# A change to a kernel

A Trainium2 kernel in Tile. Each change is traced through the code before it is run; then its result is given, and at the end why.

## The inputs

From the reference program:

~~~python
D_MODEL = 1024
BATCH = 1
SEQ = 1024
DEPTH = 1
MEM_LEN = 256
HEAD_DIM = 64
Q_BLOCK = 128
EPS = 1e-6
SB_HEADS = 8
SB_WIDTH = SB_HEADS * HEAD_DIM
DIL_CONFIG = ((128, 1), (512, 4), (2048, 16))
N_DIL_GROUPS = 3
DIL_HEADS_PER_GROUP = 4
DIL_HEADS = N_DIL_GROUPS * DIL_HEADS_PER_GROUP
DIL_WIDTH = DIL_HEADS * HEAD_DIM
DIL_OUT_WIDTH = DIL_HEADS_PER_GROUP * HEAD_DIM
DIL_STREAM_KEYS = 128
ALIBI_MAX_BIAS = 8.0
MEM_HEADS = 4
MEM_HEAD_DIM = 128
MEM_WIDTH = MEM_HEADS * MEM_HEAD_DIM
N_BRANCHES = 3
IN_WIDTH = 3 * SB_WIDTH + 3 * DIL_WIDTH + MEM_WIDTH
IN_SPLITS = (SB_WIDTH, 2 * SB_WIDTH, 3 * SB_WIDTH,
             3 * SB_WIDTH + DIL_WIDTH, 3 * SB_WIDTH + 2 * DIL_WIDTH, 3 * SB_WIDTH + 3 * DIL_WIDTH)
PEER_HEADS = 8
PEER_KEYS = 128
PEER_EXPERTS = PEER_KEYS * PEER_KEYS
PEER_TOPK = 16
PEER_QDIM = 256
PEER_HALF = PEER_QDIM // 2
PEER_CHUNK = 128
kernel_name = 'hybrid_sb_dilated_mem_peer_block'
_drawn_inputs = setup_inputs
def setup_inputs(seed: int = 0) -> dict:
    key = jax.random.key(seed)
    ks = jax.random.split(key, 24)
    D = D_MODEL
    def nrm(k, shape, scale):
        return jax.random.normal(k, shape, jnp.float32) * scale
    def gain(k, n):
        return 1.0 + 0.02 * jax.random.normal(k, (DEPTH, n), jnp.float32)
    return {
        'x': nrm(ks[0], (BATCH, SEQ, D), 1.0),
        'mem': nrm(ks[1], (BATCH, MEM_LEN, D), 1.0),
        'g_mix': gain(ks[2], D),
        'g_mem': gain(ks[3], D),
        'w_in': nrm(ks[4], (DEPTH, D, IN_WIDTH), D ** -0.5),
        'w_mem_kv': nrm(ks[5], (DEPTH, D, 2 * MEM_WIDTH), D ** -0.5),
        'g_q_dil': gain(ks[6], HEAD_DIM),
        'g_k_dil': gain(ks[7], HEAD_DIM),
        'g_q_mem': gain(ks[8], MEM_HEAD_DIM),
        'g_k_mem': gain(ks[9], MEM_HEAD_DIM),
        'w_o_sb': nrm(ks[10], (DEPTH, SB_WIDTH, D), SB_WIDTH ** -0.5),
        'w_o_dil': nrm(ks[11], (DEPTH, DIL_OUT_WIDTH, D), DIL_OUT_WIDTH ** -0.5),
        'w_o_mem': nrm(ks[12], (DEPTH, MEM_WIDTH, D), MEM_WIDTH ** -0.5),
        'w_gate': nrm(ks[13], (DEPTH, D, N_BRANCHES * D), D ** -0.5),
        'b_gate': nrm(ks[14], (DEPTH, N_BRANCHES * D), 0.02),
        'w_out': nrm(ks[15], (DEPTH, D, D), D ** -0.5),
        'g_ffn': gain(ks[16], D),
        'w_peer_q': nrm(ks[17], (DEPTH, D, PEER_HEADS * PEER_QDIM), D ** -0.5),
        'peer_subkeys': nrm(ks[18], (DEPTH, PEER_HEADS, 2, PEER_KEYS, PEER_HALF), PEER_HALF ** -0.5),
        'peer_u': nrm(ks[19], (DEPTH, PEER_EXPERTS, D), D ** -0.5),
        'peer_v': nrm(ks[20], (DEPTH, PEER_EXPERTS, D), (PEER_HEADS * PEER_TOPK) ** -0.5),
    }
def setup_inputs(seed=0):
    import zlib
    import numpy as np
    out = dict(_drawn_inputs(seed))
    spreads = {}
    factors = {'g_mix': 5.316,
     'g_mem': 8.0,
     'g_q_dil': 8.0,
     'g_k_dil': 8.0,
     'g_q_mem': 8.0,
     'g_k_mem': 8.0,
     'b_gate': 8.0,
     'g_ffn': 42.388}
    for name, (base, spread) in spreads.items():
        noise = np.random.default_rng([zlib.crc32(name.encode()), seed]).standard_normal(out[name].shape)
        drawn = base * np.exp(spread * noise) if base else spread * noise
        out[name] = __import__('jax').numpy.asarray(drawn.astype(out[name].dtype))
    for name, factor in factors.items():
        out[name] = (out[name] * factor).astype(out[name].dtype)
    return out
~~~

## The kernel

This version passes the check below. Parts that the changes do not touch are left out, as marked.

~~~python
from contextlib import ExitStack
import concourse.bass as bass
import concourse.tile as tile
from concourse import mybir
from concourse._compat import with_exitstack
F32 = mybir.dt.float32
BF = mybir.dt.bfloat16
I32 = mybir.dt.int32
U32 = mybir.dt.uint32
AF = mybir.ActivationFunctionType
OP = mybir.AluOpType
AX = mybir.AxisListType.X
PSUM = bass.MemoryType.PSUM
DRAM = bass.MemoryType.DRAM
D = 1024
T = 1024
NT = T // 128
KD = D // 128
MEM = 256
EPS = 1e-6
HUGE = 1e30
SLOPES = [2.0 ** (-8.0 * (i + 1) / 12.0) for i in range(12)]
DIL = ((1, 1), (4, 4), (16, 7))
NB_SB = 12
F32R = mybir.dt.float32r
MANUAL = dict(engines={mybir.EngineType.Activation})
GROUPS = (2, 3, 3)
DENSE = (4, 6)
ND = len(DENSE)
PAUSE = 4
LAG = 1
RUN = 22
BW = 295.0, 360.0
SLOW = 1.38, 1.1
TOKEN_NS, TOKEN_BYTES = 700.0, 128 * 8192 + 3 * 8192.0
LEAST = 3000.0
SPLIT = (0,)
AHEAD = 2
UP, VP = 5, 6
GMAX = max(GROUPS)
NMAX = GMAX * 128
SUB = 2
NS = SUB * 128
QB = 8
SETS = {AF.Exp: "natural_log_exp_and_others", AF.Ln: "natural_log_exp_and_others",
        AF.Gelu: "gelu_and_others", AF.Tanh: "gelu_and_others"}
class Pipe:
    def __init__(self):
        self.items = []
    def tick(self):
        for it in list(self.items):
            f = it.pop(0)
            if f is not None:
                f()
            if not it:
                self.items.remove(it)
    def push(self, *parts):
        self.items.append(list(parts))
# ... lines 59 to 62 left out
def block_kernel(ctx: ExitStack, tc: tile.TileContext, io):
    nc = tc.nc
    pool = lambda name, bufs, **kw: ctx.enter_context(tc.tile_pool(name=name, bufs=bufs, **kw))
    gat = pool("gat", 1)
    gw = pool("gw", 2)
    sc = pool("sc", 2)
    keep = pool("keep", 4)
    tk = pool("tk", 1)
    gm = pool("gm", 2)
    ps = pool("ps", 5, space=PSUM)
    pg = pool("pg", 1, space=PSUM)
# ... lines 74 to 80 left out
    const = pool("const", 1)
    wp = pool("wp", 4)
    wide = pool("wide", 2)
    big = pool("big", 3)
    act = pool("act", 1)
    kvp = pool("kvp", 1)
    tmp = pool("tmp", 2)
    small = pool("small", 2)
    TD = ND * 128
# ... lines 90 to 93 left out
        return ps.tile([128, 512], F32, name="bank")
# ... lines 95 to 103 left out
    def actf(out, in_, f, **kw):
        s = SETS.get(f)
        if s and table[0] != s:
            nc.scalar.preload_act_table_set(s)
            table[0] = s
        nc.scalar.activation(out, in_, f, **kw)
    nc.gpsimd.iota(iota, pattern=[[1, 128]], base=0, channel_multiplier=0,
                   allow_small_or_imprecise_dtypes=True)
    dmat = tmp.tile([128, 2, NS], F32, name="S", bufs=1)[:, 0, :128]
    nc.gpsimd.iota(dmat, pattern=[[1, 4], [4, 32]], base=0, channel_multiplier=0,
                   allow_small_or_imprecise_dtypes=True)
    rows = keep.tile([128, 4], F32, bufs=1)
# ... lines 116 to 119 left out
    nc.vector.tensor_copy(rows[:, 0:2], rint)
    nc.vector.tensor_scalar(rows[:, 1:2], rows[:, 1:2], 4.0, None, op0=OP.mult)
    nc.vector.tensor_add(rows[:, 2:3], rows[:, 0:1], rows[:, 1:2])
    nc.vector.tensor_scalar(dmat, dmat, rows[:, 2:3], None, op0=OP.subtract)
    ident = keep.tile([128, 128], F32, bufs=1)
    nc.vector.tensor_scalar(ident, dmat, 0.0, None, op0=OP.is_equal)
    diagneg = const.tile([128, 128], F32)
    nc.vector.tensor_scalar(diagneg, dmat, 0.0, -HUGE, op0=OP.is_le, op1=OP.mult)
    ntri = const.tile([128, 128], F32)
    nc.vector.tensor_scalar(ntri, dmat, 0.0, -1.0, op0=OP.is_le, op1=OP.mult)
    eps = const.tile([128, 1], F32)
    nc.vector.memset(eps, EPS)
    none = const.tile([128, 1], F32)
    nc.vector.memset(none, -1.0)
    nones = none.to_broadcast([128, 128])
    ones = const.tile([128, 128], F32)
    nc.vector.memset(ones, 1.0)
    ones64 = const.tile([128, 128], F32)
# ... lines 138 to 140 left out
    pj = tmp.tile([96, 32], I32, name="onm")
    nc.gpsimd.iota(pj, pattern=[[-1, 32]], base=0, channel_multiplier=1)
    nc.vector.tensor_scalar(pj, pj, 31, None, op0=OP.bitwise_and)
    onehot = const.tile([96, 32], BF)
# ... lines 145 to 148 left out
    nc.vector.tensor_scalar(rows[:, 3:4], rows[:, 0:1], 8.0, None, op0=OP.mult)
    for j in range(QB):
        nc.vector.tensor_scalar(spread[:, j, :], iota[:, :32], rows[:, 3:4], float(j), op0=OP.subtract,
                                op1=OP.is_equal)
    gofs, gwid, gnum, o = [], [], [], 0
    for dil, nb in DIL:
        gofs.append(o)
        gwid.append(128 if dil == 1 else 32)
        gnum.append(nb + 1 if dil == 1 else min(NT, nb + GMAX))
        o += gnum[-1] * gwid[-1]
    EW = max(o, 2 * NS, 2 * MEM)
    gaps = const.tile([128, o], F32)
    def gap_tables():
        d32 = tmp.tile([128, 32], F32, name="on")
        nc.vector.tensor_scalar(d32, iota[:, :32], 4.0, rows[:, 1:2], op0=OP.mult, op1=OP.subtract)
        for (dil, nb), o, w, num in zip(DIL, gofs, gwid, gnum):
            diff = dmat if dil == 1 else d32
            for bd in range(num):
                c = o + (num - 1 - bd) * w
                t = gaps[:, c:c + w]
                bad = tmp.tile([128, 128], F32, name="on")[:, :w]
                b2 = tmp.tile([128, 128], F32, name="onm")[:, :w]
                nc.vector.tensor_scalar(t, diff, -1.0, 128.0 * bd, op0=OP.mult, op1=OP.add)
                nc.vector.tensor_scalar(bad, t, 0.0, HUGE, op0=OP.is_lt, op1=OP.mult)
                nc.vector.tensor_scalar(b2, t, float(128 * dil), HUGE, op0=OP.is_gt, op1=OP.mult)
                nc.vector.tensor_max(bad, bad, b2)
                if dil > 4:
                    gi = small.tile([128, 32], I32, name="gi")
                    nc.vector.tensor_copy(gi, t)
                    nc.vector.tensor_scalar(gi, gi, dil - 1, None, op0=OP.bitwise_and)
                    nc.vector.tensor_scalar(b2, gi, 0.0, HUGE, op0=OP.not_equal, op1=OP.mult)
                    nc.vector.tensor_max(bad, bad, b2)
                nc.vector.tensor_max(t, t, bad)
    vecs = const.tile([128, io["vecs"].shape[1]], F32)
    nc.scalar.dma_start(vecs, io["vecs"])
    g_mix, g_mem = vecs[:, 0:8], vecs[:, 8:16]
    b_gate = vecs[:, 16:40]
    gq_dil, gk_dil = vecs[:, 40:41], vecs[:, 41:42]
    gq_mem, gk_mem = vecs[:, 42:43], vecs[:, 43:44]
    hb = const.tile([128, 24], F32)
    nc.vector.tensor_scalar(hb, b_gate, 0.5, None, op0=OP.mult)
    gs = const.tile([128, 2], F32)
# ... lines 191 to 199 stand in the diff
    c_dv = dram.tile([2, 128, NT, 128], F32, name="c_dv")
    c_dvc = dram.tile([4, T // 4, 4, 128], F32, name="c_dvc")
    c_mem = dram.tile([128, 2048], F32, name="c_mem")
    xres = dram.tile([NT, 128, D], F32, name="xres")
    b3d = dram.tile([NT, 4, 3, 32, D], BF, name="b3d")
    h2d = dram.tile([ND, 128, KD, 128], F32, name="h2d")
    gd = dram.tile([TD // 32, 128, 128, 32], F32, name="gd")
    def count(ap):
        n = 4.0
        for d in ap.shape:
            n *= d
        moved[0] += n
    def load(out, src):
        count(out)
        nc.sync.dma_start(out, src)
    BR = ((0, 4), (4, 2), (6, 4))
    def weight_order(gidx):
        split = gidx in SPLIT
        every = slice(0, 8)
        if gidx == 0:
            for h in range(8):
                yield "w_kv", h, every, split and h < 4
        for p in range(4):
            for x in range(3):
                yield "w_in", 4 * x + p, every, split and x < 2
        for pp in range(2):
            for g in range(3):
                for x in range(3):
# ... lines 228 to 236 stand in the diff
        for hp in range(16):
            yield "w_pq", hp, every, split
    def halves(hi, lo, src):
        actf(hi, src, AF.Copy)
        nc.vector.tensor_sub(lo, src, hi)
        return hi, lo
    def row_buffer(kind):
        return gat.tile([128, D], F32, name=kind, bufs=UP if kind == "u" else VP)
    def spare():
        return row_buffer("u").bitcast(F32R), row_buffer("v").bitcast(F32R)
    class Weights:
        def __init__(self, gidx):
            self.order = weight_order(gidx)
            self.ready = []
            self.ahead = 1 if gidx == 0 else 2
        def prepare(self):
            e = next(self.order, None)
            if e is None:
                return
            key, i, ks, split = e
# ... lines 257 to 259 left out
            if split:
                w = halves(*(x.rearrange("p (k c) -> p k c", k=8) for x in spare()), w)
            self.ready.append((key, i, w))
        def __call__(self, key, i):
# ... lines 264 to 268 left out
            k, j, w = self.ready.pop(0)
            assert (k, j) == (key, i), (k, j, key, i)
            return w
    def rstd_rows(ssq, n, dim):
        y = tmp.tile([128, NMAX], F32, name="rs")
        a = tmp.tile([128, NMAX], F32, name="sq")
# ... lines 275 to 278 left out
        nc.vector.scalar_tensor_tensor(a[:, :n], a[:, :n], -0.5, ssq, op0=OP.mult, op1=OP.mult)
        nc.vector.scalar_tensor_tensor(y[:, :n], a[:, :n], 1.5, y[:, :n], op0=OP.add, op1=OP.mult)
        return y
    def norm_T(xT, n, gain, out):
        p = bank()
        for k in range(KD):
            sq = tmp.tile([128, NMAX], F32, name="sq")
            actf(sq[:, :n], xT[:, k, :n], AF.Square)
            mm(p[:, :n], ones, sq[:, :n], start=k == 0, stop=k == KD - 1)
        yield
        y = rstd_rows(p[:, :n], n, D)
        for k in range(KD):
            nc.vector.scalar_tensor_tensor(out[:, k, :n], xT[:, k, :n], gain[:, k:k + 1], y[:, :n],
                                           op0=OP.mult, op1=OP.mult)
        yield
    def proj_T(w, h, n):
        p = bank()
# ... lines 296 to 310 stand in the diff
        return [(t[:, :, :min(NS, n - x * NS)], x * NS, min(NS, n - x * NS)) for x, t in enumerate(h)]
    def both(gidx, h, n):
        if gidx not in SPLIT:
# ... lines 314 to 322 stand in the diff
        def part():
            q = bank()
            mm(q[:, :n], lhs, sq[:, :n], start=True, stop=True)
            done(rstd_rows(q[:, :n], n, dim))
        return part
    def proj_v(w, hT, G, v, j0):
        p = bank()
        for i in range(G):
            for k in range(KD):
                mm(p[:, i * 128:(i + 1) * 128], hT[0][:, k, i * 128:(i + 1) * 128], w[:, k, :],
                   start=k == 0, stop=k == KD - 1)
        actf(v[:, j0:j0 + G, :], p[:, :G * 128].rearrange("p (g c) -> p g c", g=G), AF.Copy)
    def memory_kv(pipe, weights, mh):
        kv = big.tile([128, 2048], F32, name="big")
        kTm = kv[:, :1024].rearrange("p (h m) -> p h m", h=4)
        vm = kv[:, 1024:].rearrange("p (m c) -> p m c", m=2)
        for h in range(4):
            p = proj_T(weights("w_kv", h), mh, MEM)
            def done(y, p=p, h=h):
                nc.vector.scalar_tensor_tensor(kTm[:, h, :], p[:, :MEM], gk_mem, y[:, :MEM],
                                               op0=OP.mult, op1=OP.mult)
            part = head_norm(p, MEM, 128, ones, done)
            pipe.tick()
            pipe.push(part)
            yield
        for h in range(4):
            proj_v(weights("w_kv", 4 + h), mh, 2, vm[:, :, h * 128:(h + 1) * 128], 0)
            pipe.tick()
            yield
        nc.scalar.dma_start(c_mem, kv)
    def subs(G):
        return [(i, min(SUB, G - i)) for i in range(0, G, SUB)]
    def stick_breaking(pipe, weights, hT, n0, G, oT):
        N = G * 128
        t0 = n0 * 128
        for p in range(4):
            kv = big.tile([128, 2048], F32, name="big")
            kT = kv[:, :1024]
            v = kv[:, 1024:].rearrange("p (t c) -> p t c", t=NT)
            if n0:
                load(kT[:, :t0], c_sbk[p, :, :t0])
                load(v[:, :n0], c_sbv[p, :, :n0])
            q = qpad[:, 2 * (p % 3):2 * (p % 3) + 2]
            pq = proj_T(weights("w_in", p), hT, N)
            for s in range(2):
                r = slice(64 * s, 64 * s + 64)
                nc.vector.tensor_scalar(q[r, s, :N], pq[r, :N], 0.125, None, op0=OP.mult)
            pipe.tick()
            yield
            pk = proj_T(weights("w_in", 4 + p), hT, N)
            actf(kT[:, t0:t0 + N], pk[:, :N], AF.Copy)
            pipe.tick()
            yield
            proj_v(weights("w_in", 8 + p), hT, G, v, n0)
            if n0 + G < NT:
# ... lines 378 to 384 left out
    def stick_single(pipe, kT, v, q, n, out):
        S = tmp.tile([128, 2, NS], F32, name="S", bufs=1)[:, :, :128]
        box = {}
        for b in range(n, -1, -2):
# ... lines 389 to 391 left out
            for x, y in enumerate(bs):
# ... lines 393 to 397 left out
            e = tmp.tile([128, EW], F32, name="e")[:, :512].rearrange("p (x s n) -> p x s n", x=2, s=2)
# ... lines 399 to 401 left out
            sp = tmp.tile([128, 2, NS], F32, name="sp").rearrange("p x (s n) -> p x s n", s=2)
# ... lines 403 to 417 left out
            def part2(b=b, bs=bs, e=e):
                if b == n:
                    box["o"] = bank()
                for x, y in enumerate(bs):
# ... lines 422 to 429 left out
    def stick_part(pipe, kT, v, q, n0, G, out):
        N = G * 128
        nl = n0 + G - 1
        S = tmp.tile([128, 2, NS], F32, name="S", bufs=1)
        box = {}
        for b in range(nl, -1, -1):
# ... lines 436 to 445 left out
            e = tmp.tile([128, EW], F32, name="e")[:, :2 * NS].rearrange("p (s n) -> p s n", s=2)
# ... lines 447 to 449 left out
            sp = tmp.tile([128, 2, NS], F32, name="sp")
# ... lines 451 to 458 left out
                           skip_group_check=True)
                actf(e[:, :, c0:N], z[:, :, c0:N], AF.Exp)
                if b:
                    if dg:
                        nc.vector.tensor_copy(S[:, :, c0:off], sp[:, :, c0:off])
                    if off < N:
                        nc.vector.tensor_add(S[:, :, off:N], S[:, :, off:N], sp[:, :, off:N])
            def part2(b=b, c0=c0, e=e):
                if b == nl:
                    box["o"] = bank()
                for s in range(2):
                    mm(box["o"][64 * s:64 * s + 64, c0:N], v[:, b, 64 * s:64 * s + 64],
                       e[:, s, c0:N], start=b == nl, stop=b == 0, skip_group_check=True)
                if b == 0:
                    nc.vector.tensor_copy(out, box["o"][:, :N])
            pipe.tick()
            pipe.push(part1, part2)
            yield
    def dilated(pipe, weights, hT, n0, G, oT, between):
        N = G * 128
        t0 = n0 * 128
        for pp in range(2):
            ks, vs, b0s = [], [], []
            for g, (dil, nb) in enumerate(DIL):
                pr = 2 * g + pp
                b0 = max(0, n0 - nb)
                cap = min(NT, nb + GMAX)
                pool_, name = (kvp, "k0") if g == 0 else (big, "big")
                kv = pool_.tile([128, cap * 128 if g == 0 else 2048], F32, name=name)
                k = kv[:, :cap * 128]
                w0 = (n0 - b0) * 128
                if n0:
                    load(k[:, :w0], c_dk[pr, :, b0 * 128:t0])
                if g == 0:
                    v = kvp.tile([128, cap, 128], F32, name="v")
                    vn = v[:, n0 - b0:n0 - b0 + G]
                    if n0:
                        load(v[:, :n0 - b0], c_dv[pp, :, b0:n0])
                else:
                    v = kv[:, 1024:].rearrange("p (h c d) -> p h c d", h=2, c=4)
                    vn = tmp.tile([128, 2, NS], F32, name="sp").rearrange("p s n -> p (s n)")
                    vn = vn[:, :N].rearrange("p (g c) -> p g c", c=128)
                pq = proj_T(weights("w_in", NB_SB + pr), hT, N)
                def done_q(y, pq=pq, g=g):
                    for s in range(2):
                        r = slice(64 * s, 64 * s + 64)
                        nc.vector.scalar_tensor_tensor(qpad[r, 2 * g + s, :N], pq[r, :N], gs[r, 0:1],
# ... lines 506 to 510 left out
                pk = proj_T(weights("w_in", NB_SB + 6 + pr), hT, N)
                def done_k(y, pk=pk, k=k, w0=w0, pr=pr):
                    nc.vector.scalar_tensor_tensor(k[:, w0:w0 + N], pk[:, :N], gk_dil, y[:, :N],
                                                   op0=OP.mult, op1=OP.mult)
                    if n0 + G < NT:
# ... lines 516 to 520 left out
                proj_v(weights("w_in", NB_SB + 12 + pr), hT, G, vn, 0)
                if g == 0:
                    if n0 + G < NT:
# ... lines 524 to 530 left out
                ks.append(k)
                vs.append(v)
                b0s.append(b0)
# ... lines 534 to 539 left out
            for _ in range(2):
                next(between)
                yield
            for i in range(G):
                n = n0 + i
                on = tmp.tile([128, 128], F32, name="on")
                for s in range(2):
                    j = 2 * pp + s
                    P = tmp.tile([128, EW], F32, name="e")
# ... lines 549 to 551 left out
                    for g, (dil, nb) in enumerate(DIL):
                        z = zs[g > 0]
                        w = gwid[g]
                        lo = max(0, n - nb) if g == 0 else b0s[g]
                        cnt = n - lo + 1
                        if g == 0:
                            k0 = (lo - b0s[0]) * 128
                            mm(z[:, :cnt * 128], qpad[:, s, i * 128:(i + 1) * 128], ks[0][:, k0:k0 + cnt * 128],
                               start=True, stop=True)
                            zg = z[:, :cnt * 128]
                            for x in range(cnt):
                                chunks.append((0, lo - b0s[0] + x, 128, x * 128))
                        else:
                            kc = ks[g][:, :cnt * 128].rearrange("p (t c a) -> p t c a", c=4, a=32)
                            for c in range(4):
                                mm(z[32 * c:32 * c + 32, zc:zc + cnt * 32].rearrange("p (t a) -> p t a", a=32),
                                   qpad[:, 2 * g + s, i * 128 + 32 * c:i * 128 + 32 * c + 32], kc[:, :, c, :],
                                   start=True, stop=True, skip_group_check=True)
                            zg = z[:, zc:zc + cnt * 32]
                            for ch in range(0, cnt * 32, 128):
                                chunks.append((g, ch // 128, min(128, cnt * 32 - ch), col + ch))
# ... lines 573 to 584 left out
                    def part0(P=P, chunks=chunks, full=full, sts=[]):
                        sts.clear()
                        for c in range(0, len(chunks), 4):
                            pt = bank()
                            part = chunks[c:c + 4]
                            for x, (_, _, m, pc) in enumerate(part):
                                flip(pt[:m, x * 128:(x + 1) * 128], P[:, pc:pc + m])
                            st = tmp.tile([128, 512], F32, name="pT")
                            f = max(0, min(4, full - c))
                            if f:
                                actf(st[:, :f * 128], pt[:, :f * 128], AF.Copy)
                            for x in range(f, len(part)):
                                m = part[x][2]
                                actf(st[:m, x * 128:(x + 1) * 128], pt[:m, x * 128:(x + 1) * 128], AF.Copy)
                            sts.append(st)
                    sts = part0.__defaults__[3]
                    def part1(chunks=chunks, sts=sts, mx=mx, s=s, on=on, vs=vs):
                        oo = bank()
                        last = len(chunks) - 1
                        for x, (g, ch, m, _) in enumerate(chunks):
# ... lines 605 to 615 left out
                    def part2(on=on, i=i, pp=pp):
                        pt = bank()
                        flip(pt[:, :128], on)
                        actf(oT[:, 4 + pp, i * 128:(i + 1) * 128], pt[:, :128], AF.Copy)
# ... lines 620 to 622 left out
    def memory_attn(pipe, weights, hT, n0, G, oT):
        N = G * 128
        kv = wide.tile([128, 8 * NMAX], F32, name="wide")[:, :2048]
# ... lines 626 to 628 left out
        for h in range(4):
            pq = proj_T(weights("w_in", NB_SB + 18 + h), hT, N)
            parts = [memory_part(hT, i, g, oT, h, kTm, vm) for i, g in subs(G)]
            def done(y, pq=pq, parts=parts):
                for (box, *_), (i, g) in zip(parts, subs(G)):
                    c = slice(i * 128, (i + g) * 128)
                    q = box["q"] = tmp.tile([128, NS], F32, name="q")
# ... lines 636 to 639 left out
            steps = [lambda fs=fs: [f() for f in fs] for fs in zip(*(p[1:] for p in parts))]
            pipe.push(part, *steps)
            yield
    def memory_part(hT, i0, G, oT, h, kTm, vm):
        N = G * 128
        box = {}
        def scores():
# ... lines 647 to 652 left out
            if i0:
                P = tmp.tile([128, NMAX], F32, name="rs")[:, None, :MEM]
            else:
                P = tmp.tile([128, 2, MEM], F32, name="S", bufs=1)
# ... lines 657 to 661 left out
        def mix():
# ... lines 663 to 667 left out
            st = tmp.tile([128, 2, NS], F32, name="sp").rearrange("p s n -> p (s n)")
            actf(st[:, :G * 256], pt[:, :G * 256], AF.Copy)
            box["st"] = st
        def mix2():
            st = box["st"]
            o = bank()
            for i in range(G):
                for m in range(2):
                    mm(o[:, i * 128:(i + 1) * 128], st[:, (2 * i + m) * 128:(2 * i + m + 1) * 128],
                       vm[:, m, h * 128:(h + 1) * 128], start=m == 0, stop=m == 1)
            box["on"] = on = tmp.tile([128, 2, 128], F32, name="onm")
            for i in range(G):
                nc.vector.tensor_scalar(on[:, i, :], o[:, i * 128:(i + 1) * 128],
                                        box["mx"][:, 6 + i:7 + i], None, op0=OP.mult)
        def back():
            pt = bank()
            for i in range(G):
                flip(pt[:, i * 128:(i + 1) * 128], box["on"][:, i, :])
# ... lines 686 to 694 stand in the diff
                yield 1
                wo = weights("w_o", n)
                y = bank()
                for k in range(nk):
                    mm(y[:, :N], wo[:, k, :], oT[:, k0 + k, :N], start=k == 0, stop=k == nk - 1)
                if br == 0:
                    nc.vector.scalar_tensor_tensor(mT[:, n, :N], t[:, :N], 1.0, y[:, :N], op0=OP.add,
                                                   op1=OP.mult)
                else:
                    nc.vector.scalar_tensor_tensor(t[:, :N], t[:, :N], 1.0, y[:, :N], op0=OP.add,
                                                   op1=OP.mult)
                    nc.vector.tensor_add(mT[:, n, :N], mT[:, n, :N], t[:, :N])
                yield 1
    def out_proj(weights, mT, n0, G, x2):
        for i in range(G):
            load(x2[:, i, :], io["x"][n0 + i])
        for c in range(8):
            w = weights("w_out", c)
# ... lines 713 to 722 left out
    def ffn_norm(x2, n0, G, h2T):
# ... lines 724 to 740 left out
        for i in range(G):
            c = slice(i % SUB * 128, i % SUB * 128 + 128)
            for k in range(0, 8, 4):
# ... lines 744 to 746 left out
                actf(h2T[i // SUB][:, k:k + 4, c], pt.rearrange("p (a b) -> p a b", a=4), AF.Copy)
# ... lines 748 to 750 left out
    def ffn_store(h2, n0, G, h2T):
        write = None
        for i in range(G):
            n = n0 + i
            if n in DENSE:
                nc.scalar.dma_start(h2d[DENSE.index(n)],
                                    h2T[i // SUB][:, :, i % SUB * 128:i % SUB * 128 + 128])
                continue
            for part in range(3):
                if write:
                    nc.scalar.dma_start(*write)
                b = tmp.tile([128, 2, NS], F32, name="sp").rearrange("p s n -> p (s n)").bitcast(BF)
# ... lines 763 to 775 left out
    def select(pipe, weights, h2T, n0, G, out):
        N = G * 128
        sides(9999)
        subk = big.tile([128, 16, 128], F32, name="big")
        load(subk, io["subk"])
        scs = [wide.tile([128, 8 * NMAX], F32, name="wide")[:, :2048].rearrange("p (a b) -> p a b", a=16)
               if G > SUB and i == 1 else sc.tile([128, 16, 128], F32, name="sc") for i in range(G)]
        lists = [new_lists()]
        if n0 + G == NT:
            a, b = (gm.tile([128, 2, 2, 128], F32, name="ab") for _ in range(2))
            a, c, b = a[:, 0], a[:, 1], b[:, 0]
            half = lambda t: t.rearrange("p h (a b) -> p (h a) b", b=16)
            lists.append((half(a).rearrange("p (h z) b -> p h z b", z=2),
                          half(b).rearrange("p (h z) b -> p h z b", z=2).bitcast(U32),
                          half(c)[:, 0:8], half(c)[:, 8:16].bitcast(U32)))
        for hp in range(16):
            p = proj_T(weights("w_pq", hp), h2T, N)
            q = tmp.tile([128, EW], F32, name="e")
            actf(q[:, :N], p[:, :N], AF.Copy)
            def part(hp=hp, q=q):
# ... lines 796 to 799 left out
                for i in range(G):
                    actf(scs[i][:, hp, :], z[:, i * 128:(i + 1) * 128], AF.Copy)
            def first(hp=hp):
                for l, x in zip(lists, scs):
# ... lines 804 to 809 left out
        side.append(topk(n0, G, scs, out, lists))
# ... lines 811 to 820 left out
    def candidates(sc):
        return sc.rearrange("p a b -> p (a b)")[:, 0:896].rearrange("p (h c) -> p h c", h=8)
# ... lines 823 to 828 left out
    def topk(n0, G, scs, out, lists):
        for i in range(G):
# ... lines 831 to 843 left out
            flat = lambda t: t.rearrange("p h a -> p (h a)")
# ... lines 845 to 852 left out
            for z, (op, near, away, less) in enumerate(((OP.logical_shift_right, 4, 2, -12.0),
                                                        (OP.bitwise_and, 15, 3, 0.0))):
                nc.vector.tensor_scalar(ab[:, z], pos, near, None, op0=op)
# ... lines 856 to 863 left out
            for half in range(2):
                for k0, w, o in ((0, 8, 0), (8, 16, 512)):
                    shape = [128, 8, 8, w]
                    oh = room[:, o:o + 64 * w].rearrange("p (h k w) -> p h k w", h=8, k=8)
                    nc.vector.tensor_tensor(oh, af[:, half, :, k0:k0 + 8, None].to_broadcast(shape),
                                            iota[:, None, None, :w].to_broadcast(shape), OP.is_equal)
                    nc.vector.tensor_mul(oh, oh, f16[:, :, half, None, :w].to_broadcast(shape))
                    nc.vector.tensor_reduce(sel[:, half].rearrange("p (h k) -> p h k", h=8)[:, :, k0:k0 + 8],
# ... lines 872 to 879 left out
            for _ in range(LAG):
                yield
            pt = pg.tile([128, 512], F32, name="pb", bufs=2) if behind[0] else bank()
            if n0 + i in DENSE:
                flip(pt[:, 0:128], sel[:, 0, :])
                flip(pt[:, 128:256], sel[:, 1, :])
                flip(pt[:, 256:384], flat(ge))
                sl = gm.tile([128, 3, 128], F32, name="sl", bufs=1)
                actf(sl, pt[:, :384].rearrange("p (a b) -> p a b", a=3), AF.Copy)
                chosen.append(sl)
                stored.append(n0 + i)
# ... lines 891 to 893 left out
            for z, src in enumerate((idx, flat(ge))):
# ... lines 895 to 905 left out
            out.append((n0 + i, iT, gT))
            yield
    def phase1(gidx, n0, G, out):
        N = G * 128
        pipe = Pipe()
        weights = Weights(gidx)
        hT = wide.tile([128, 8, NMAX], F32, name="wide")
        load(hT[:, :, :N], io["xT"][:, :, n0 * 128:n0 * 128 + N])
        norm = norm_T(hT, N, g_mix, hT)
        if gidx == 0:
            memT = big.tile([128, 8, MEM], F32, name="big")
            load(memT, io["memT"])
            mh = big.tile([128, 8, MEM], F32, name="big")
            yield from norm_T(memT, MEM, g_mem, mh)
            kv = memory_kv(pipe, weights, both(gidx, mh, MEM))
# ... lines 921 to 923 left out
            next(norm)
            yield next(kv)
            yield next(kv)
            hT = both(gidx, hT, N)
            yield from kv
            weights.ahead = AHEAD
            gap_tables()
        else:
            yield from norm
            hT = both(gidx, hT, N)
        oT = act.tile([128, 10, NMAX], F32, name="oT")
        yield from stick_breaking(pipe, weights, hT, n0, G, oT)
        mem = memory_attn(pipe, weights, hT, n0, G, oT)
        yield from dilated(pipe, weights, hT, n0, G, oT, mem)
        yield from mem
        mT = wide.tile([128, 8, NMAX], F32, name="wide")
        pipe.flush()
# ... lines 941 to 946 stand in the diff
    def rows_of(n, c):
        b3 = gw.tile([96, D], BF, name="b3")
        nc.sync.dma_start(b3, b3d[n, c].rearrange("s t d -> (s t) d"))
        return b3
    def quarters(dram_tile, c):
        return [dram_tile[32 * c:32 * c + 32, 256 * k:256 * k + 256] for k in range(4)]
    class Experts:
        def __init__(self):
            self.tile = None
            self.us, self.vs = [], []
            self.todo = []
            self.behind = []
            self.hbs = {}
        def spread_rows(self, n, box, g):
            if (n, g) in self.hbs:
                return
            c, jj = divmod(g, QB)
# ... lines 964 to 966 left out
            for hh in range(2):
                f = slice(hh * 512, (hh + 1) * 512)
                pb = pg.tile([128, 512], F32, name="pb", bufs=2)
                nc.tensor.matmul(pb, which[:, jj].rearrange("p q s -> p (q s)"), box["b3"][:, f],
                                 start=True, stop=True)
                actf(hb[:, f], pb, AF.Copy)
        def fetch(self, kind, ap):
# ... lines 974 to 976 left out
            (self.us if kind == "u" else self.vs).append(t)
        def supply(self):
            while len(self.us) < UP:
                if self.tile is None:
                    if not ready:
                        break
                    self.tile = ready.pop(0)
# ... lines 984 to 988 left out
                self.todo.append((n, gT, box, g, i, ap))
# ... lines 990 to 996 left out
        def run_behind(self):
            for it in list(self.behind):
                f = it.pop(0)
# ... lines 1000 to 1003 left out
        def step(self):
            self.supply()
            n, gT, box, g, i, ap = self.todo.pop(0)
            c, jj = divmod(g, QB)
            if i == 0:
                if jj == 4:
                    row = box["row"] = gw.tile([128, 256], F32, name="row", bufs=1)
                    for k, src in enumerate(quarters(xres[n], c)):
# ... lines 1012 to 1015 left out
                self.hb = self.hbs.pop((n, g))
                self.parts = gw.tile([128, 4], F32, name="parts")
            self.run_behind()
            self.fetch("v", ap)
            u = self.us.pop(0)
            nc.vector.scalar_tensor_tensor(u, u, 1.0, self.hb, op0=OP.mult, op1=OP.mult,
                                           accum_out=self.parts[:, i:i + 1])
            if i == 2 and self.todo[1:]:
                m, _, near, h, j, _ = self.todo[1]
                if j == 0:
                    self.spread_rows(m, near, h)
            if i == 3:
                ge = gw.tile([128, 4], F32, name="gel")
                wz = gw.tile([128, 4, 32], F32, name="wz")
                def gelu(ge=ge, parts=self.parts):
                    actf(ge, parts, AF.Gelu)
                def weights(ge=ge, wz=wz):
                    nc.vector.tensor_mul(ge, ge, gT[:, c, jj, :])
                    nc.vector.tensor_mul(wz, ge[:, :, None].to_broadcast([128, 4, 32]),
                                         spread[:, jj, None, :].to_broadcast([128, 4, 32]))
                def sums(i, wz=wz, box=box):
# ... lines 1037 to 1039 left out
                    v = self.vs.pop(0)
                    h = 256 * (c % 2)
                    for k in range(4):
                        nc.tensor.matmul(po[32 * k:32 * k + 32, h:h + 256], wz[:, i, :],
                                         v[:, 256 * k:256 * k + 256], start=jj == 0 and i == 0,
                                         stop=jj == QB - 1 and i == 3, skip_group_check=True)
                    if jj == QB - 1 and i == 3:
                        row = box["row"]
                        nc.vector.tensor_add(row, row, po[:, h:h + 256])
                        for k, dst in enumerate(quarters(io["out"][n], c)):
                            nc.scalar.dma_start(dst, row[32 * k:32 * k + 32])
                self.behind.append([gelu, weights, lambda: [sums(x) for x in range(4)]])
            return g == 31 and i == 3
        def flush(self):
            while self.behind:
                self.run_behind()
    def mmr(out, lhsT, rhs, **kw):
        cost[0] += rhs.shape[-1] / 2.4 + 3
        nc.tensor.matmul(out, lhsT, rhs, **kw)
    def room():
        if late_pool:
            return late_pool[0].tile([128, TD // 32, 8, 32], F32, name="g").rearrange("p b i t -> p (b i) t")
        return big.tile([128, 64, 32], F32, name="big")
    def gate_matrix():
        late = None
        for i in range(ND):
            yield i
            sl = chosen.pop(0)
            for tb in range(4):
                sg = [room() for _ in range(2)]
                for t4 in range(0, 32, 2):
                    t = tb * 32 + t4
                    ab = gm.tile([128, 2, 2, 128], F32, name="ab")
                    shape = [128, 2, 128]
                    nc.vector.tensor_tensor(ab[:, 1], iota[:, None, :].to_broadcast(shape),
                                            sl[:, 1, t:t + 2, None].to_broadcast(shape), OP.is_equal)
                    for x in range(2):
                        nc.vector.tensor_scalar(ab[:, 0, x], iota, sl[:, 0, t + x:t + x + 1],
                                                sl[:, 2, t + x:t + x + 1], op0=OP.is_equal, op1=OP.mult)
                    if late:
                        late()
                    def late(ab=ab, sg=sg, t4=t4, i=i, tb=tb):
                        p = bank()[:, :256]
# ... lines 1083 to 1085 left out
                        for h in range(2):
                            actf(sg[h][:, :, t4:t4 + 2].rearrange("p i t -> p t i"),
                                 pv[:, :, h * 64:(h + 1) * 64], AF.Copy)
# ... lines 1089 to 1095 left out
                for _ in range(PAUSE):
                    yield i
        yield ND
    C = 2
    def dense():
        st = ctx.enter_context(ExitStack())
        dp = st.enter_context(tc.tile_pool(name="dp", bufs=2))
        late_pool.append(dp)
# ... lines 1104 to 1107 left out
        whole = dp.tile([128, C, D], F32, name="vr")
        for i in range(ND):
            load(whole[:, i].rearrange("p (k t) -> p k t", k=KD), h2d[i])
        hh = dp.tile([128, KD, TD], F32R, name="hh", bufs=1)
        hl = dp.tile([128, KD, TD], F32R, name="hl", bufs=1)
        def split_tokens():
            for i in range(ND):
                r = whole[:, i].rearrange("p (k t) -> p k t", k=KD)
                c = slice(i * 128, (i + 1) * 128)
                actf(hh[:, :, c], r, AF.Copy)
                nc.vector.tensor_sub(hl[:, :, c], r, hh[:, :, c])
# ... lines 1119 to 1122 left out
        def split(r, x, name):
            hi = dp.tile([128, D], F32R, name=name + "h")
            lo = dp.tile([128, D], F32R, name=name + "l")
            actf(hi, r[:, x], AF.Copy)
            nc.vector.tensor_sub(lo, r[:, x], hi)
            return hi, lo
        ur, us, ws, vr, gts = {}, {}, {}, {}, {}
        def near(e):
# ... lines 1131 to 1133 left out
        def take(e):
            us[e] = split(near(e), e % C, "u")
        def early(e):
            a = bank()[:, :TD].rearrange("p (i t) -> p i t", i=ND)
            u = near(e)
            for k in range(KD):
                mm(a, u[:, e % C, k * 128:(k + 1) * 128], whole[:, :, k * 128:(k + 1) * 128], start=k == 0,
                   stop=k == KD - 1)
            w = ws[e] = dp.tile([128, TD], F32, name="w", bufs=RUN + 2)
            actf(w.rearrange("p (i t) -> p i t", i=ND), a, AF.Gelu)
        def product(e, a):
            if e + 1 < 128:
                take(e + 1)
            uh, ul = us.pop(e)
            for k in range(KD):
                kc = slice(k * 128, (k + 1) * 128)
                mmr(a, uh[:, kc], hh[:, k, :], start=k == 0, stop=False, skip_group_check=True)
                mmr(a, ul[:, kc], hh[:, k, :], start=False, stop=False, skip_group_check=True)
                mmr(a, uh[:, kc], hl[:, k, :], start=False, stop=k == KD - 1, skip_group_check=True)
# ... lines 1153 to 1177 left out
        sums = [[bank() for _ in range(2)] for _ in range(ND)]
        ab = bank().rearrange("p (x n) -> p x n", x=2)
        def weigh(e):
            if e % 8 == 0:
                gate_load(e // 8 + 1)
            w = ws.pop(e)
            nc.vector.tensor_mul(w.rearrange("p (b t) -> p b t", t=32), w.rearrange("p (b t) -> p b t", t=32),
                                 gts[e // 8][:, :, e % 8, :])
            wh = dp.tile([128, TD], F32R, name="wh")
            wl = dp.tile([128, TD], F32R, name="wl")
            actf(wh, w, AF.Copy)
            nc.vector.tensor_sub(wl, w, wh)
            if e % C == 0:
                vr[e // C + 1] = raw(io["vd"][e // C + 1], "vr") if e + C < 128 else None
            return wh, wl, *split(vr[e // C], e % C, "v")
        now = weigh(0)
        for e in range(128):
# ... lines 1195 to 1198 left out
            wh, wl, vh, vl = now
            for i in range(ND):
                c = slice(i * 128, (i + 1) * 128)
                for half in range(2):
                    o = sums[i][half]
                    f = slice(half * 512, (half + 1) * 512)
                    mmr(o, wh[:, c], vh[:, f], start=e == 0, stop=False, skip_group_check=True)
                    mmr(o, wh[:, c], vl[:, f], start=False, stop=False, skip_group_check=True)
                    mmr(o, wl[:, c], vh[:, f], start=False, stop=e == 127, skip_group_check=True)
                yield
            now = nxt
        for i in range(ND):
            r = dp.tile([128, C, D], F32, name="ur")[:, 0]
            load(r, xres[DENSE[i]])
            for half in range(2):
                f = slice(half * 512, (half + 1) * 512)
                nc.vector.tensor_add(r[:, f], r[:, f], sums[i][half])
            nc.sync.dma_start(io["out"][DENSE[i]], r)
    ready, side, stored, late_pool, chosen = [], [], [], [], []
    behind, wait = [False], [False]
    def sides(n):
        while n and side and not wait[0]:
            if next(side[0], 0) == 0:
                side.pop(0)
            n -= 1
    gates = gate_matrix()
    def rest():
        n0 = built = 0
        odd = False
        for g in range(len(GROUPS)):
            for stage in phase1(g, n0, GROUPS[g], ready):
                if stage and built < ND:
                    want = sum(n < n0 for n in DENSE)
                    while len(stored) < want:
                        sides(1)
                    odd = not odd
                    for _ in range(999 if stage == 2 else 1 + odd):
                        if built < want:
                            built = next(gates)
                yield
            n0 += GROUPS[g]
        front.close()
        slow[0], bw[0] = SLOW[1], BW[1]
        yield from dense()
    filler = [rest()]
    slow, bw = [SLOW[0]], [BW[0]]
    pe = dma = due = 0.0
    def fill(nside):
        c, m = cost[0], moved[0]
        if next(filler[0], 0) == 0:
            filler[0] = None
        spent = (cost[0] - c + 50) * slow[0], (moved[0] - m) / bw[0]
# ... lines 1251 to 1256 left out
    while done < NT - ND or filler[0] is not None:
        if ex.more():
            due = max(due + LEAST, pe - LEAST)
            while filler[0] is not None and (dma > pe or pe < due):
# ... lines 1261 to 1275 left out
        if done == NT - ND:
            ex.flush()
def kernel(**inputs):
# ... lines 1279 to 1288 left out
    x = a["x"][0].reshape(NT, 32, 4, D).transpose(0, 2, 1, 3).reshape(T, D)
    arrays = {
        "x": x.reshape(NT, 128, D),
        "xT": x.T.reshape(KD, 128, T).transpose(1, 0, 2),
        "memT": a["mem"][0].T.reshape(KD, 128, MEM).transpose(1, 0, 2),
# ... lines 1294 to 1299 left out
        "w_gate": blocks(a["w_gate"][0]),
# ... lines 1301 to 1305 left out
        "uT": a["peer_u"][0].reshape(64, 2, 128, KD, 128).transpose(0, 4, 1, 3, 2)
# ... lines 1307 to 1314 left out
    io["out"] = nc.dram_tensor("out", (NT, 128, D), F32, kind="ExternalOutput").ap()
# ... lines 1316 to 1319 left out
    return out.reshape(NT, 4, 32, D).transpose(0, 2, 1, 3).reshape(1, T, D)
~~~

## The check

Each version is built for the chip and then run in the instruction-level simulator with its race detector on. The run must end, and the outputs must be finite and agree with the reference within bounds. A version can fail by a data race, a semaphore race, a deadlock, NaN or inf, wrong values, a read of memory that it has not written, or a refusal by the build. The simulator fills memory that was never written with NaN and refuses most reads of bytes that still belong to an earlier tile. Tile gives a tile its slot at its first write; tiles of one tag take their slots in the order in which the code first writes them, while other ready work may be reordered; a deadlock over slots is found when the kernel is built.

## Change 1, to the kernel above

~~~diff
--- before.py
+++ after.py
@@ -191,9 +191,11 @@
     nc.vector.tensor_scalar(gs[:, 0:1], gq_dil, 0.125, None, op0=OP.mult)
     nc.vector.tensor_scalar(gs[:, 1:2], gq_mem, 128.0 ** -0.5, None, op0=OP.mult)
     qpad = const.tile([128, 6, NMAX], F32)
-    for i in range(6):
-        h0 = 64 if i % 2 == 0 else 0
-        nc.vector.memset(qpad[h0:h0 + 64, i, :], 0.0)
+    def clear_qpad():
+        for i in range(6):
+            h0 = 64 if i % 2 == 0 else 0
+            nc.vector.memset(qpad[h0:h0 + 64, i, :], 0.0)
+    clear_qpad()
     c_sbk = dram.tile([4, 128, T], F32, name="c_sbk")
     c_sbv = dram.tile([4, 128, NT, 128], F32, name="c_sbv")
     c_dk = dram.tile([6, 128, T], F32, name="c_dk")
@@ -228,9 +230,13 @@
                     yield "w_in", NB_SB + 6 * x + 2 * g + pp, every, split and x < 2
             for h in range(2):
                 yield "w_in", NB_SB + 18 + 2 * pp + h, every, split
+        gate_blocks = [("w_gate", br * 8 + n, every, split) for n in range(8) for br in range(3)]
+        if not split:
+            yield gate_blocks.pop(0)
         for n in range(8):
-            for br, (k0, nk) in enumerate(BR):
-                yield "w_gate", br * 8 + n, every, split
+            for k0, nk in BR:
+                if gate_blocks:
+                    yield gate_blocks.pop(0)
                 yield "w_o", n, slice(k0, k0 + nk), False
         for c in range(8):
             yield "w_out", c, every, False
@@ -296,15 +302,17 @@
         if type(w) is tuple:
             wh, wl = w
             for k in range(KD):
-                hh, hl = (x[:, k % 4, :n] for x in h[1][k // 4])
-                mmr(p[:, :n], wh[:, k, :], hh, start=k == 0, stop=False)
-                mmr(p[:, :n], wl[:, k, :], hh, start=False, stop=False)
-                mmr(p[:, :n], wh[:, k, :], hl, start=False, stop=k == KD - 1)
+                hh, hl = (x[:, :n] for x in h[1][k])
+                mmr(p[:, :n], block_of(wh, k), hh, start=k == 0, stop=False)
+                mmr(p[:, :n], block_of(wl, k), hh, start=False, stop=False)
+                mmr(p[:, :n], block_of(wh, k), hl, start=False, stop=k == KD - 1)
             return p
         for piece, o, m in pieces(h[0], n):
             for k in range(KD):
                 mm(p[:, o:o + m], w[:, k, :], piece[:, k], start=k == 0, stop=k == KD - 1)
         return p
+    def block_of(w, k):
+        return w[k // 4][:, k % 4, :] if type(w) is list else w[:, k, :]
     def pieces(h, n):
         if type(h) is not list:
             return [(h[:, :, :n], 0, n)]
@@ -314,9 +322,36 @@
             return h, None
         parts = []
         for k in range(0, KD, 4):
-            parts.append(tuple(x.rearrange("p (k n) -> p k n", k=4) for x in spare()))
-            halves(*(x[:, :, :n] for x in parts[-1]), (h[0] if type(h) is list else h)[:, k:k + 4, :n])
+            hi, lo = (x.rearrange("p (k n) -> p k n", k=4) for x in spare())
+            halves(*(x[:, :, :n] for x in (hi, lo)), (h[0] if type(h) is list else h)[:, k:k + 4, :n])
+            parts += [(hi[:, x], lo[:, x]) for x in range(4)]
         return h, parts
+    def gate_tokens(hT, N):
+        a, b, c = (big.tile([128, 2048], F32, name="big").bitcast(F32R) for _ in range(3))
+        sq = tmp.tile([128, NMAX], F32, name="sq").bitcast(F32R)
+        rows = lambda t, o, m: t[:, o:o + m * NMAX].rearrange("p (k n) -> p k n", k=m)
+        hi = ((rows(a, 0, 5), 0, 5), (rows(b, 0, 3), 5, 3))
+        lo = ((rows(b, 3 * NMAX, 2), 0, 2), (rows(c, 0, 5), 2, 5), (rows(sq, 0, 1), 7, 1))
+        his, los = [], []
+        for t, k, m in hi:
+            actf(t[:, :, :N], hT[0][:, k:k + m, :N], AF.Copy)
+            his += [t[:, x] for x in range(m)]
+        for t, k, m in lo:
+            los += [t[:, x] for x in range(m)]
+            for x in range(m):
+                nc.vector.tensor_sub(t[:, x, :N], hT[0][:, k + x, :N], his[k + x][:, :N])
+        return hT[0], list(zip(his, los))
+    def gate_halves(j, w):
+        four = lambda t: t.rearrange("p (k c) -> p k c", c=128)
+        if j % 2:
+            flat = qpad.rearrange("p s n -> p (s n)").bitcast(F32R)
+            return halves(*(flat[:, x * 1024:x * 1024 + 1024].rearrange("p (k c) -> p k c", k=8) for x in range(2)), w)
+        hi = [four(kvp.tile([128, 512], F32, name="k0").bitcast(F32R)),
+              kvp.tile([128, 4, 128], F32, name="v").bitcast(F32R)]
+        lo = [four(tmp.tile([128, 512], F32, name="pT").bitcast(F32R)) for _ in range(2)]
+        for x in range(2):
+            halves(hi[x], lo[x], w[:, 4 * x:4 * x + 4])
+        return hi, lo
     def head_norm(p, n, dim, lhs, done):
         sq = tmp.tile([128, NMAX], F32, name="sq")
         actf(sq[:, :n], p[:, :n], AF.Square)
@@ -686,9 +721,21 @@
             actf(oT[:, 6 + h, i0 * 128:i0 * 128 + N], pt[:, :N], AF.Copy)
         return box, scores, mix, mix2, back
     def gating(pipe, weights, hT, N, oT, mT):
+        whole = hT[1] is None
+        index = [br * 8 + n for n in range(8) for br in range(3)]
+        if whole:
+            near = weights("w_gate", index[0]), hT
+            hT = gate_tokens(hT, N)
+        j = 0
         for n in range(8):
             for br, (k0, nk) in enumerate(BR):
-                p = proj_T(weights("w_gate", br * 8 + n), hT, N)
+                if whole:
+                    (w, h), j = near, j + 1
+                    if j < 24:
+                        near = gate_halves(j, weights("w_gate", index[j])), hT
+                else:
+                    w, h = weights("w_gate", br * 8 + n), hT
+                p = proj_T(w, h, N)
                 t = tmp.tile([128, EW], F32, name="e")
                 actf(t[:, :N], p[:, :N], AF.Tanh, bias=hb[:, br * 8 + n:br * 8 + n + 1], scale=0.5)
                 pipe.tick()
@@ -941,6 +988,8 @@
         yield from gating(pipe, weights, hT, N, oT, mT)
         x2 = wide.tile([128, GMAX, D], F32, name="wide")
         yield from out_proj(weights, mT, n0, G, x2)
+        if gidx not in SPLIT and n0 + G < NT:
+            clear_qpad()
         h2T = [big.tile([128, 8, NS], F32, name="big") for _ in subs(G)]
         yield from ffn_norm(x2, n0, G, h2T)
         yield from select(pipe, weights, both(gidx, h2T, N), n0, G, out)
~~~

### Trace

1. The hunks in order:
 - `clear_qpad()`: the six half-row memsets of `qpad` become a function that is called once at the old place.
 - `weight_order`: for groups outside `SPLIT`, one `w_gate` block is yielded early.
 - `proj_T`: `h[1]` now holds one (hi, lo) pair per k. `block_of` accepts a list of two 4-block tiles.
 - `both`: flattens its pairs to eight.
 - `gate_tokens`: three `big` tiles and one `sq` tile.
 - `gate_halves`: odd j uses `qpad`; even j uses tags `k0`, `v` and two `pT`.
 - `gating`: prepares the next gate block one step ahead.
 - `phase1`: `clear_qpad()` after `out_proj` for groups outside `SPLIT` that are not the last. With `SPLIT = (0,)` and `GROUPS = (2, 3, 3)` that means group 1 only.

2. Weight order. For a group outside `SPLIT` the sequence is g0, g1, o0, g2, o1, and so on to g23, o22, o23. `gating` asks for index[0] first. In the first trip it asks for index[1], then `w_o`; in trip 24, j is 24 and no gate block is asked for. The generator's `if gate_blocks:` is false there too. For group 0 nothing is popped early, so gate and `w_o` alternate as before. The assertion `(k, j) == (key, i)` holds throughout.

3. Indices of `proj_T` and `both`. For group 0, `parts` has two times four pairs, and `h[1][k]` for k = 0..7 selects the same slices as `h[1][k // 4]` with `k % 4` did. For groups 1 and 2 in trip 1, `near` holds the plain `w` with the old `hT`, whose `h[1]` is None. `type(w) is tuple` is false there, so only `h[0]` is read. From trip 2 on, `w` is a tuple and `hT` is the result of `gate_tokens`.

4. Sizes in `gate_tokens`: NMAX is 384. Tile a holds 5 × 384 = 1920 of 2048. Tile b holds 3 + 2 rows, again 1920. Tile c holds 5, also 1920, and `sq` holds 1 × 384. hi covers k 0–4 and 5–7; lo covers 0–1, 2–6 and 7. All eight of each are written for `:N` before they are read. `his[k + x]` gives the right hi row.

5. Sizes in `gate_halves`: `qpad` has 6 × 384 = 2304 columns and 2048 are used. `k0` and `v` take 512 columns, `pT` 512 each. Question: does the single slot of `k0` and `v` block? Even j = 2 is prepared in trip 2, and its predecessor j = 0 is the plain block. j = 4 is prepared in trip 4, after trip 3 issued the projection that reads j = 2. Slots come free in order. For odd j the reuse of `qpad` is a tracked write after read: j = 3 is prepared in trip 3, after the projection of j = 1 was issued in trip 2.

6. Does `qpad` come back to zero for the next attention? Group 1 spoils it; `clear_qpad()` follows with 5 < 8 and restores the off-head halves. Group 2 ends at 8, after which no attention reads it. This closes.

7. Who else takes `big` while a, b and c live? The pool is `pool("big", 3)`, so a, b, c take every slot. Each of the projections in trips 2 to 24 reads all eight hi and lo rows, so all three tiles stay live until the last projection of the gating. Users of the tag include `room()`: while `late_pool` is empty it returns `big.tile([128, 64, 32], ...)`. `late_pool` is filled only in `dense()`, which `rest` enters after all groups.

8. When is `room()` called? `gate_matrix` does `sg = [room() for _ in range(2)]` once per `tb`. It is driven from `rest`: `if stage and built < ND`. The gating yields 1 twice per trip, 48 times in a group. In group 1, n0 = 2, and `want` = sum(n < 2 for 4, 6) = 0, so `next(gates)` is not called. In group 2, n0 = 5, so `want` = 1 and `built` = 0. The loop `while len(stored) < want: sides(1)` first makes sure that token tile 4 has been chosen.

9. Group 2, first yield of the gating: `gate_tokens` has already run, so in code order a, b, c come before any `sg`. `odd` becomes True and `range(1 + odd)` is two: the first `next(gates)` reaches `yield i`, the second pops `sl` and creates two `sg` tiles. `late` writes `p = bank()[:, :256]`, then copies it with `actf(sg[h][:, :, t4:t4 + 2]...)`. These copies are the first writes of `sg`, so they need a `big` slot. No slot is free until a, b or c has its last reader, the projection of trip 24.

10. Can other work go ahead until then? `MANUAL` pins Activation to the written order, so stuck copies also block the Activation work written after them. Besides, each `late` holds a slot of tag `bank` until its copies are done. `ps` has 5 slots, and each later `bank()` of the gating (`proj_T`'s p, then y) is of the same tag and is first written in code order. Each `tb` makes 16 `late` steps (t4 = 0, 2, .., 30). Where the t4 loop yields lies in left-out lines; if it yields each time, 48 gating yields at 1 or 2 calls give about 72 calls, far over five `late` banks. If it does not yield there, 16 arise at once.

11. Followed to the end: after at most five `late` products, all five banks wait for copies into `sg`; `sg` waits for `big`; `big` waits for the remaining gate projections; those wait for a bank. The cycle closes on any schedule. Before the change the gating took no `big` tile, so `sg` could use the slots that the dilated tiles had left.

12. Remaining places: `sq` keeps one of its two slots over the gating; `pipe.flush()` has already run the head norms, so little contends there. `pT` with its two slots is used by dilated work that is also flushed. New operands are PE, ACT and DVE accesses to SBUF; bitcasts to F32R are already used in `spare()`. GpSimd touches none of them.

13. Weighing: the index, order and zero-restoring work is sound. The slot cycle in group 2 needs no special timing, since the code order of the tags fixes it, and it is met when the kernel is built, before any value is computed. The forecast is a deadlock over slots.

Verdict before the run: it deadlocks (chance of passing: 5 in 100).

### Result

The version deadlocked.

~~~text
DeadlockException: Deadlock detected!
Tile b3_19729 (needed by I-19730, InstDMACopy from kernel.py::998) is waiting for a slot of tag 'b3' (without tag= or offset=, a tile's tag is its name) of pool 'gw' (bufs=2); all of that tag's slots are held by b3_16965, b3_18762.
Tile row_19724 (needed by I-19725, InstDMACopy from kernel.py::1061) is waiting for a slot of tag 'row' (without tag= or offset=, a tile's tag is its name) of pool 'gw' (bufs=1); all of that tag's slots are held by row_18290.
Tile big_18280 (needed by I-18360, InstActivation from kernel.py::109) is waiting for a slot of tag 'big' (without tag= or offset=, a tile's tag is its name) of pool 'big' (bufs=3); all of that tag's slots are held by big_18250, big_18251, big_18252.
Tile ab_18529 (needed by I-18530, InstTensorTensor from kernel.py::1123) is waiting for a slot of tag 'ab' (without tag= or offset=, a tile's tag is its name) of pool 'gm' (bufs=2); all of that tag's slots are held by ab_18419, ab_18457.
Tile bank_18461 (needed by I-18462, InstMatmult from kernel.py::100) is waiting for a slot of tag 'bank' (without tag= or offset=, a tile's tag is its name) of pool 'ps' (bufs=5); all of that tag's slots are held by bank_18357, bank_18383, bank_18414, bank_18423, bank_18452.
Tile pb_18679 (needed by I-18680, InstMatmult from kernel.py::1019) is waiting for a slot of tag 'pb' (without tag= or offset=, a tile's tag is its name) of pool 'pg' (bufs=2); all of that tag's slots are held by pb_18492, pb_18495.
Tile v_18486 (needed by I-18489, InstDMACopy from kernel.py::1024) is waiting for a slot of tag 'v' (without tag= or offset=, a tile's tag is its name) of pool 'gat' (bufs=6); all of that tag's slots are held by v_18297, v_18308, v_18333, v_18366, v_18434, v_18445.
[cut]
~~~

## Trying a fix

Step 11 found this cycle: big_18280, likely the first sg, waits on big_18250 to big_18252, likely a, b and c; bank_18461 finds all five banks held. Due gates must be emitted before gate_tokens, through the existing stage 2. The message is cut.

~~~diff
--- before.py
+++ after.py
@@ -725,4 +725,5 @@
         index = [br * 8 + n for n in range(8) for br in range(3)]
         if whole:
+            yield 2
             near = weights("w_gate", index[0]), hT
             hT = gate_tokens(hT, N)
~~~

In group 2 want is 1, so up to 999 calls finish token tile 4 before a, b and c exist; built then equals want, and no sg falls inside the gating. In group 1 want is 0. The dilated readers of big are flushed by then. Risks are the burst of gate work, changed pacing of the expert steps, and a later fault that the deadlock hid. The slots favour a pass. Chance of passing: 82 in 100.

The patched version was refused by the build.

~~~text
DOES NOT COMPILE: [INTERNAL_ERROR] [NCC_INLA001] Unhandled exception with message: === BIR verification failed ===
Reason: Instruction output is consumed by FP32r matmult I-9120 but is not rounded to FP32r
Instruction: I-749
Opcode: TensorScalarPtr
Instruction Source: (TensorScalarPtr: I-749)Source Kernel "kernel:"File "kernel.py",line 404
Output index: 0
Argument AP:
Access Pattern: [[2304,64],[1,256]]
Offset: 0
Memory Location: {qpad_168}@SB<0,107136>(128x9216)#Internal DebugInfo: <qpad_168||[128, 6, 384]>
[cut]
~~~

### A second try, on top of the first

The deadlock is gone: the build now schedules the kernel and refuses it later. I-749 is a TensorScalarPtr that writes 64 partitions by 256 columns at offset 0 of qpad_168, and FP32r matmult I-9120 reads that location. These are likely the F32 query writes of stick_breaking in group 0 and a gate projection. gate_halves lets odd j view qpad as F32R, and qpad is one tile for the whole kernel, so F32 writes of attention count as producers. Odd j needs a tile of its own, written only as F32R. A wide tile holds 3072 columns against 2048 needed; hT is last read by the first gate projection, so this tile and mT fit the two slots. The sq, big, k0, v and pT operands are already fresh tiles. The message is cut.

~~~diff
--- before.py
+++ after.py
@@ -342,8 +342,7 @@
                 nc.vector.tensor_sub(t[:, x, :N], hT[0][:, k + x, :N], his[k + x][:, :N])
         return hT[0], list(zip(his, los))
-    def gate_halves(j, w):
+    def gate_halves(j, w, flat):
         four = lambda t: t.rearrange("p (k c) -> p k c", c=128)
         if j % 2:
-            flat = qpad.rearrange("p s n -> p (s n)").bitcast(F32R)
             return halves(*(flat[:, x * 1024:x * 1024 + 1024].rearrange("p (k c) -> p k c", k=8) for x in range(2)), w)
         hi = [four(kvp.tile([128, 512], F32, name="k0").bitcast(F32R)),
@@ -728,4 +727,5 @@
             near = weights("w_gate", index[0]), hT
             hT = gate_tokens(hT, N)
+            flat = wide.tile([128, 8 * NMAX], F32, name="wide").bitcast(F32R)
         j = 0
         for n in range(8):
@@ -734,5 +734,5 @@
                     (w, h), j = near, j + 1
                     if j < 24:
-                        near = gate_halves(j, weights("w_gate", index[j])), hT
+                        near = gate_halves(j, weights("w_gate", index[j]), flat), hT
                 else:
                     w, h = weights("w_gate", br * 8 + n), hT
~~~

Every write of flat is now an F32R result of halves, and odd blocks reuse it as they reused qpad. Its first write precedes that of mT; memory attention frees one wide slot, the first gate projection frees hT's, and x2 starts after the gating. The clearing of qpad becomes redundant but harmless. The risk is a hidden wide user in left-out lines, or another refused operand. A pass is likely. Chance of passing: 83 in 100.

The patched version passed the check.

The run confirms that with both tries in place the version passes; it was not run on a chip. The patch cures both faults for the check. Given up are the interleaving of tile 4's gate work with group 2's gating and the use of `qpad` for odd blocks. The later `clear_qpad()` call now restores nothing that the gating spoiled, so it could go. That left-out lines take no conflicting `wide` tile was a guess. That 999 calls finish tile 4 rests on how often the left-out lines of `gate_matrix` yield.

## Why change 1 failed

A rule that the case rests on, from the code and the message: a slot returns only after its tile's last use, here its last reader. Before the change the gating took no `big` tile, so `room()` found slots while it ran.

The second refusal gives another rule: an operand of an FP32r matmult needs its computing writers, such as this TensorScalarPtr, to round to FP32r, and by the message the build looks at writers of the same tile, in earlier phases too. A bitcast of a tile into which other code computes F32 values, as line 404 does here, does not meet it, even where F32R halves overwrite it before the matmult. `spare()` passes because each call takes fresh tiles. Before the change the printed lines read `qpad` only through `mm`, in the attention's products.

On a chip. The build stops while the instructions are being ordered, so no program exists and nothing reaches a chip.

The trace in hindsight. The forecast was right. Steps 7 to 11 decided it.

Step 11's "all five banks wait for copies into `sg`" is not shown. The ids suggest a mix: `ab_18419` is followed four ids later by `bank_18423`, and `ab_18457` by `bank_18461`, so `bank_18452` between them is likely the gating's own.

Step 9's "`odd` becomes True" rests on left-out yields, since earlier stages may also toggle `odd`; the result does not depend on it. Step 10 left open where the `t4` loop yields; the ids suggest that it yields between its steps, since `v_18434` and `v_18445` of pool `gat`, which the expert steps fetch, lie between `ab_18419` and `ab_18457`.

The trace missed the second fault. Step 12 took the bitcasts in `spare()` as a precedent, but those are on fresh tiles, while `qpad` is one tile that the attention also writes as F32.

To carry over. When a change makes a long phase hold every slot of a tag, list each generator that runs interleaved with that phase and check whether one first writes a tile of the same tag before the phase's last reader. It deadlocks if the rest of the phase also waits for a slot that this blocked work holds, such as a bank, or for an instruction that a pinned engine order, such as the one `MANUAL` gives Activation, holds behind it. When it also views an existing tile as F32R for a matmult, check every other writer of that tile.
